# A change to a kernel

A Trainium2 kernel in raw Bass. Each change is traced through the code before it is run; then its result is given, and at the end why.

## The inputs

From the reference program:

~~~python
D_MODEL = 1024
BATCH = 1
SEQ = 256
DEPTH = 1
DEC_BATCH = 8
DEC_SEQ = 16
PAST_LEN = 512
CHUNK = 64
Q_BLOCK = 128
TOK_BLOCK = 128
EPS = 1e-6
H_A = 8
KVH_A = 2
GRP_A = H_A // KVH_A
DH_A = 64
H_IDX = 8
D_IDX = 64
TOPK_MAX = 256
H_B = 4
DK_B = 64
DV_B = 128
ROT_BASE = 10000.0
W_A = H_A * DH_A
W_B = H_B * DV_B
D_MIX = W_A + W_B
SPLIT_SIZES = (H_A * DH_A, KVH_A * DH_A, KVH_A * DH_A, H_IDX * D_IDX, D_IDX, H_IDX,
               H_B * DK_B, H_B * DK_B, H_B * DV_B, W_B)
D_IN = H_A * DH_A + 2 * KVH_A * DH_A + H_IDX * D_IDX + D_IDX + H_IDX + 2 * H_B * DK_B + H_B * DV_B + W_B
N_KEYS = 128
N_EXPERTS = N_KEYS * N_KEYS
PEER_HEADS = 8
PEER_TOPK = 16
D_PKEY = 256
D_PHALF = D_PKEY // 2
kernel_name = 'hybrid_dsa_retention_peer_stream_step'
_drawn_inputs = setup_inputs
def setup_inputs(seed: int = 0) -> dict:
    key = jax.random.key(seed)
    ks = jax.random.split(key, 16)
    def nrm(k, shape, s):
        return jax.random.normal(k, shape, jnp.float32) * s
    return {
        'x_prompt': nrm(ks[0], (BATCH, SEQ, D_MODEL), 1.0),
        'x_sample': nrm(ks[1], (DEC_BATCH, DEC_SEQ, D_MODEL), 1.0),
        'cache_attn_k': nrm(ks[2], (DEPTH, DEC_BATCH, PAST_LEN, KVH_A, DH_A), 1.0),
        'cache_attn_v': nrm(ks[3], (DEPTH, DEC_BATCH, PAST_LEN, KVH_A, DH_A), 1.0),
        'cache_idx_k': nrm(ks[4], (DEPTH, DEC_BATCH, PAST_LEN, D_IDX), 1.0),
        'state_retention': nrm(ks[5], (DEPTH, DEC_BATCH, H_B, DK_B, DV_B), 0.5),
        'ln1_g': 1.0 + nrm(ks[6], (DEPTH, D_MODEL), 0.02),
        'w_in': nrm(ks[7], (DEPTH, D_MODEL, D_IN), D_MODEL ** -0.5),
        'w_out': nrm(ks[8], (DEPTH, D_MIX, D_MODEL), D_MIX ** -0.5),
        'ln2_g': 1.0 + nrm(ks[9], (DEPTH, D_MODEL), 0.02),
        'peer_w_query': nrm(ks[10], (DEPTH, D_MODEL, PEER_HEADS * D_PKEY), D_MODEL ** -0.5),
        'peer_keys1': nrm(ks[11], (DEPTH, N_KEYS, D_PHALF), D_PHALF ** -0.5),
        'peer_keys2': nrm(ks[12], (DEPTH, N_KEYS, D_PHALF), D_PHALF ** -0.5),
        'peer_u': nrm(ks[13], (DEPTH, N_EXPERTS, D_MODEL), D_MODEL ** -0.5),
        'peer_v': nrm(ks[14], (DEPTH, N_EXPERTS, D_MODEL), PEER_HEADS ** -0.5),
        'ln_final_g': 1.0 + nrm(ks[15], (D_MODEL,), 0.02),
    }
def setup_inputs(seed=0):
    import zlib
    import numpy as np
    out = dict(_drawn_inputs(seed))
    spreads = {}
    factors = {}
    for name, (base, spread) in spreads.items():
        noise = np.random.default_rng([zlib.crc32(name.encode()), seed]).standard_normal(out[name].shape)
        drawn = base * np.exp(spread * noise) if base else spread * noise
        out[name] = jnp.asarray(drawn.astype(out[name].dtype))
    for name, factor in factors.items():
        out[name] = (out[name] * factor).astype(out[name].dtype)
    return out
~~~

## The kernel

This version passes the check below. Parts that the changes do not touch are left out, as marked.

~~~python
from contextlib import ExitStack
import numpy as np
import concourse.bass as bass
from concourse import mybir
F32 = mybir.dt.float32
BF16 = mybir.dt.bfloat16
U32 = mybir.dt.uint32
ALU = mybir.AluOpType
ACT = mybir.ActivationFunctionType
AX = mybir.AxisListType
P = 128
D = 1024
KC = D // P
TILES = 3
NTOK = TILES * P
STREAMS, STEPS, PAST = 8, 16, 512
HA, KVH, GRP, DH = 8, 2, 4, 64
HI = 8
HB, DK, DV = 4, 64, 128
# ... lines 20 to 23 left out
HP, KP, NK = 8, 16, 128
UNITS = TILES * HP
# ... lines 26 to 28 left out
RING = 2
# ... lines 30 to 33 left out
LG = [float(np.log(np.float32(1.0) - np.float32(2.0) ** np.float32(-5.0 - h))) for h in range(HB)]
def constants():
# ... lines 36 to 44 left out
    own = (t[:, None] // STEPS == np.arange(STREAMS)[None, :])
    kds = own[:, :, None] * np.exp((STEPS - 1 - t % STEPS)[:, None, None] * lg)
# ... lines 47 to 62 left out
    c["ident"] = np.eye(P)
    c["pair"] = (t[:, None] % 64 == t[None, :] % 64)
    return {k: np.ascontiguousarray(v, dtype=np.float32) for k, v in c.items()}
def build(nc, a, o):
    with ExitStack() as ctx:
# ... lines 68 to 72 left out
        ident = sb("ident", [P, P])
# ... lines 74 to 76 left out
        keysT = sb("keysT", [P, 2, NK])
        ids = sb("ids", [P, RING * KP], U32)
# ... lines 79 to 99 left out
        ps = ctx.enter_context(nc.psum_tensor("ps", [P, 8, 512], F32))
# ... lines 101 to 116 left out
        B = wtf[:, SLOT:3 * SLOT]
        C = wtf[:, 3 * SLOT:4 * SLOT]
# ... lines 119 to 159 left out
        vb = {0: vb0, 1: at(B, 7552, 512), 2: at(C, 0, 512)}
# ... lines 161 to 206 left out
        flat = [at(work, 3712 + i * 2 * KP, 2 * KP).rearrange("p (e k) -> p e k", e=2) for i in range(2)]
# ... lines 208 to 214 left out
        half_id = at(work, 3840, 32).rearrange("p (e k) -> p e k", e=2)
# ... lines 216 to 238 left out
        w_in = {n: sem("w_" + n) for n in ("kv", "qi", "qa", "vb", "qkb", "gb", "out0", "out1", "out2", "out3")}
# ... lines 240 to 268 left out
        q_twice, qz_zero, qz_set, qz_used, kz_set = (sem(n) for n in ("q_twice", "qz_zero", "qz_set", "qz_used", "kz_set"))
# ... lines 270 to 272 left out
        q_ps, q_sb, sc2_ps, topped, best_set, gexp, chosen, spread_ps, picked = (sem(n) for n in (
            "q_ps", "q_sb", "sc2_ps", "topped", "best_set", "gexp", "chosen", "spread_ps", "picked"))
# ... lines 275 to 277 left out
        chain = sem("dve_chain")
# ... lines 279 to 289 left out
        AHEAD, HURRIED, FAST = (1, 2, 15, 16), (2, 3, 7, 8, 11, 12, 16), (2, 3, 16, 17, 18)
# ... lines 291 to 303 left out
        def spread_psum(u):
            return ps[:, 5 if u else 4, 256:256 + 2 * KP]
        def own(u):
            return slice(u % RING * KP, (u % RING + 1) * KP)
        class Clock:
            now = -1
            def until(self, n):
                while self.now < n:
                    yield
# ... lines 313 to 318 left out
        def _(sp):
            sp.dma_start(x[:, 0, :], a["x"][0]).then_inc(x_in[0], 16)
            sp.dma_start(g1b, a["ln1_g"].partition_broadcast(P)).then_inc(g1_in, 16)
            sp.dma_start(ident[:], a["ident"]).then_inc(ident_in, 16)
# ... lines 323 to 330 left out
            for i, name in ((4, "qkb"), (3, "vb"), (5, "gb")):
# ... lines 332 to 336 left out
            def load_q(k):
                if k == 1:
                    sp.wait_ge(qa_ps, 3)
                elif 0 < k < 7:
                    sp.wait_ge(q_ps, [u for u in range(UNITS) if q_load(u) < k][-1] + 1)
# ... lines 342 to 410 left out
        def _(pool):
            def take_rstd(n):
                pool.wait_ge(msd, n + 1)
                pool.tensor_tensor(rstd[:, n:n + 1], ms[:, n:n + 1], half4[:, 0:1], ALU.pow).then_inc(rsd, 1)
            def group_rstd(t):
                pool.wait_ge(o_var, t + 1)
                pool.tensor_tensor(rstd4[:], veps[:], half4[:], ALU.pow).then_inc(o_rstd, 1)
            pool.memset(euler[:], float(np.e))
            pool.memset(half4[:], -0.5).then_inc(half_set, 1)
            pool.wait_ge(half_set, 1)
            for n in range(TILES):
                take_rstd(n)
            pool.wait_ge(kv_ps, TILES)
            pool.memset(wz, 0.0).then_inc(wz_zero, 1)
            group_rstd(0)
            pool.wait_ge(wout, 2)
            pool.memset(wz, 0.0).then_inc(wz_zero, 1)
            take_rstd(H2_STAT[0])
            def gate_exp(u):
                pool.wait_ge(best_set, u + 1)
                pool.tensor_tensor(ebest[:, u % 2, :], euler[:, 0:1].broadcast_to([P, KP]), below[:], ALU.pow).then_inc(gexp, 1)
            gate_exp(0)
            gates_after = {gate_after(u): u for u in range(1, UNITS)}
# ... lines 434 to 440 stand in the diff
                    pool.wait_ge(q_ps, 2)
                if SWITCH + G <= n < SWITCH + WIDE:
                    pool.wait_ge(wout, 2 * TILES)
                elif n >= G:
                    pool.wait_ge(acc, before // 2 + 1)
                pool.indirect_dma_start(row[s], None, a["uv"], bass.IndirectOffsetOnAxis(
                    ap=ids[:, own(n // KP).start + n % KP:own(n // KP).start + n % KP + 1], axis=0)).then_inc(landed[s], 16)
            def gather_last():
                first = UNITS * KP - 4
                pool.wait_ge(last_set, 1)
                half = [bass.IndirectOffsetOnAxis(ap=last_ids[:, j:j + 1], axis=0) for j in range(4)]
                quarter = bass.IndirectOffsetOnAxis(ap=last_ids[:, 4:5], axis=0)
                halves = a["uv"].rearrange("n (i d) -> (n i) d", i=2)
                quarters = a["uv"].rearrange("n (i d) -> (n i) d", i=4)
                for j in range(4):
                    s, _, before = ring(first + j)
                    pool.wait_ge(acc, before // 2 + 1)
                    pool.indirect_dma_start(row[s][:, 0:D], None, halves, half[j]).then_inc(landed[s], 16)
                for j in range(3):
                    s = ring(first + j)[0]
                    pool.indirect_dma_start(row[s][:, D:2 * D], None, halves, half[j], element_offset=D).then_inc(v_landed[j // 2], 16)
                for e in range(2):
                    s = ring(first + 3)[0]
                    pool.indirect_dma_start(row[s][:, D + e * 512:D + (e + 1) * 512], None, quarters, quarter,
                                            element_offset=D + e * 512).then_inc(v_landed[1 + e], 16)
            for n in range(UNITS * KP):
                if n < UNITS * KP - 4:
                    gather(n)
                elif n == UNITS * KP - 4:
# ... lines 470 to 479 left out
                if n == 103:
                    pool.wait_ge(same_set, 1)
                    pool.wait_ge(summed, OWN + 2)
                    pool.tensor_tensor(dmask_s, dmask_b[:, :, 0:P], same.rearrange("p (h i) -> p h i", h=1).broadcast_to([P, HB, P]),
                                       ALU.mult).then_inc(dmask_set, 1)
# ... lines 485 to 500 left out
        def _(pe):
            def mm(out, lhsT, rhs, start=True, stop=True):
                return nc.tensor.matmul(out, lhsT, rhs, start=start, stop=stop)
            def tr(out, in_, k=P):
                return nc.tensor.transpose(out, in_, ident[0:k, 0:k])
# ... lines 506 to 575 left out
            pe.wait_ge(w_in["qkb"], 16)
# ... lines 577 to 586 left out
            pe.wait_ge(w_in["vb"], 16)
# ... lines 588 to 672 left out
                pe.wait_ge(gained, e + 1)
                for c in range(4 * e, 4 * e + 4):
                    last = tr(ps[:, 3 * e, (c % 4) * P:(c % 4 + 1) * P], h2[:, c * P:(c + 1) * P])
                if e:
                    last.then_inc(h2t_ps, 1)
            def h2_t(t):
                pe.wait_ge(hready, TILES + t + 1)
                if t == 1:
                    pe.wait_ge(gb_sb, 3)
                    pe.wait_ge(mt_sb, 2)
                if t == 2:
                    pe.wait_ge(pv_sb, ATT[2] + STREAMS)
                for c in range(KC):
                    last = tr(ps[:, 3 * (c // 4), (c % 4) * P:(c % 4 + 1) * P], h2[:, c * P:(c + 1) * P])
                last.then_inc(h2t_ps, 1)
            def query_part(u, part):
                t, h = divmod(u, HP)
                if part == 0:
                    if h == 0:
                        pe.wait_ge(h2t_act, t + 1)
                        pe.wait_ge(h2t_dve, t + 1)
                    if u == 0:
                        pe.wait_ge(x1_done, 2)
# ... lines 696 to 702 stand in the diff
                    elif k == MOVED:
                        pe.wait_ge(q_moved, 4)
                    else:
                        pe.wait_ge(q_in[max(0, k - 6)], 16 * (k + 1 if k < 7 else 1))
                e, c0 = part // 4, part % 4 * 2
                for c in (c0, c0 + 1):
                    cols = slice(h % 2 * 256, h % 2 * 256 + 256)
                    head = held_q(h % 2, c) if q_load(u) == HELD else moved_q(c)[:, cols] if q_load(u) == MOVED else w_q(q_load(u))[:, c, cols]
                    last = mm(q_psum[:, e * P:(e + 1) * P], head[:, e * P:(e + 1) * P], h2T[:, c, :], c == 0, c == KC - 1)
                if part == 7:
                    last.then_inc(q_ps, 1)
            def query(u):
                for part in range(8):
                    query_part(u, part)
            def query_scores(u):
                if u == 0:
                    pe.wait_ge(keys_in, 32)
# ... lines 720 to 735 stand in the diff
                    for q in range(2):
                        last = mm(spread_psum(u)[64 * q:64 * q + 64, j * KP:(j + 1) * KP], ident[:, r],
                                  flat[u % 2].rearrange("p e (c q) -> p e q c", q=2)[:, :, q, :])
                last.then_inc(spread_ps, 1)
            def y_start(t):
                if t == 1:
                    pe.wait_ge(y_read, 1)
                if t == 2:
                    pe.wait_ge(h2r_set, 8)
                pe.wait_ge(x1_done, 2 * t + 2)
                for e in range(2):
                    last = mm(ps[:, Y_BANK[t] + e, :], ident[:], x[:, t, e * 512:(e + 1) * 512], t > 0, False)
                last.then_inc(y_init, 1)
            def add_experts(n, stop=False):
                pe.wait_ge(diagd, n + 2)
                for e in range(2):
                    if n == UNITS * KP - 4 and e == 0:
                        pe.wait_ge(v_landed[0], 32)
                    if n == UNITS * KP - 2:
                        if e == 1:
                            last.then_inc(y_half, 1)
                        pe.wait_ge(v_landed[1 + e], 16 if e else 32)
                    for j in range(2):
                        s = ring(n + j)[0]
                        last = mm(ps[64 * j:64 * j + 64, Y_BANK[n // (HP * KP)] + e, :], diag[s], row[s][:, D + e * 512:D + (e + 1) * 512], n == 0, stop)
                last.then_inc(acc, 1)
                if UNITS * KP - 12 <= n < UNITS * KP - 4:
                    for i in range(13 if n == UNITS * KP - 6 else 5):
                        mm(ps[:, 6, :], ident_bf[:], ident_bf[:].rearrange("p (g t) -> p g t", g=1).broadcast_to([P, 4, P]))
            mm(ps[:, 2, 0:P], e8[64:64 + HI, :], kiw[64:64 + HI, P:2 * P]).then_inc(w_ps, 1)
            h2_t0(0)
            index_queries(1, 6, 0, 3)
            h2_t0(1)
            index_queries(1, 6, 3, 7)
            query(0)
            index_queries(1, 6, 7, 9)
            query_scores(0)
            index_queries(1, 6, 9, 32)
            pe.wait_ge(gb_sb, 1)
            index_queries(2, 7, 0, 4)
            pe.wait_ge(qi_sb, 2)
            pe.wait_ge(wz_set, 2)
            dots_1(0)
# ... lines 779 to 785 stand in the diff
            sums_1(3)
            index_queries(2, 7, 4, 32)
            query(1)
            later_qa(0)
            query_scores(1)
            pe.wait_ge(qi_sb, 3)
            add_experts(0)
            later_qa(1)
            add_experts(2)
            pe.wait_ge(scored, 2)
            later_qa(2)
            later_qa(3)
            add_experts(4)
            clock = Clock()
            until = clock.until
            def next_queries():
                for u in range(2, UNITS):
                    yield from until(q_at(u))
                    for part in range(8):
                        query_part(u, part)
                        if part == 7 or part == 3 and u > 3 or part % 2 and u not in HURRIED:
                            yield
            def next_scores():
                for u in range(2, UNITS):
                    yield from until(scores_at(u))
                    query_scores(u)
            def next_spreads():
# ... lines 813 to 825 stand in the diff
                    if start == 32:
                        pe.wait_ge(pv_sb, 3)
                    if start == 36:
                        pe.wait_ge(vb_sb, 2)
                    if start == 42:
                        pe.wait_ge(vb_sb, 3)
                    if start == 48:
                        pe.wait_ge(gb_sb, 2)
                    natural(t, w, bank, 512, 0, 3)
                    yield
                    natural(t, w, bank, 512, 3, 6)
                    yield
                    natural(t, w, bank, 512, 6, 8).then_inc(s, 1)
            def prob_t1(c):
                pe.wait_ge(pscaled, ATT[1] + c + 1)
                if c == 1:
                    pe.wait_ge(expd, 3)
                for half, bank in enumerate((1, 2) if c == 0 else (0, 2)):
                    for j in range(4):
                        last = tr(ps[:, bank, j * P:(j + 1) * P], prob1[:, c, j, half * P:(half + 1) * P])
                    last.then_inc(pt_ps, 1)
            def values_1(c):
                pe.wait_ge(pt_sb, PT[1] + 2 * c + 2)
# ... lines 849 to 853 left out
            def retention_1():
# ... lines 855 to 870 left out
                for h in range(HB):
                    mm(ps[:, 0, h * P:(h + 1) * P], am1[:, h, P:2 * P], vb0[:, h * P:(h + 1) * P], True, False)
                    last = mm(ps[:, 0, h * P:(h + 1) * P], am1[:, h, 0:P], vb[1][:, h * P:(h + 1) * P], False, True)
# ... lines 874 to 876 left out
                for q in range(2):
                    for t in range(2):
                        kdn = kdn1 if t else kdn0
                        last = mm(ps[:, 1, q * 256:(q + 1) * 256], kdn[:, 2 * q:2 * q + 2, :],
                                  vb[t][:, q * 256:(q + 1) * 256], t == 0, t == 1)
# ... lines 882 to 905 left out
            def retention_2():
# ... lines 907 to 927 left out
                for h in range(HB):
                    mm(ps[:, 0, h * P:(h + 1) * P], am2[:, h, :], vb[2][:, h * P:(h + 1) * P], True, False)
# ... lines 930 to 935 left out
            def states_2():
                pe.wait_ge(kz_set, 4)
                pe.wait_ge(part_sb, 2)
                for q in range(4):
                    for h in range(HB):
                        last = mm(ps[:, q, h * P:(h + 1) * P], kz[q][:, h, :, :], vb[2][:, h * P:(h + 1) * P])
# ... lines 942 to 1026 left out
                    yield from until(70 if b == 4 else 56 + 3 * b)
                    if b > 0:
                        sums_2(b - 2)
                        sums_2(b - 1)
                    dots_2(b)
                    dots_2(b + 1)
                yield from until(80)
                sums_2(6)
                sums_2(7)
                yield from until(84)
                own_dots_2()
                yield from until(88)
                own_sums_2()
            def background():
                yield from attention_1()
                yield from retention_1()
                yield from until(56)
                yield from later_out(1, 3)
            def later_background():
                yield from until(78)
                h2_t(1)
                yield from until(94)
                pe.wait_ge(ret_in, 16)
                pe.wait_ge(relued, OWN + 2)
# ... lines 1051 to 1057 stand in the diff
                yield
                yield from retention_out_2(1)
                yield from until(138)
                yield from states_2()
                for b in range(STREAMS):
                    yield from until(ATT2 + 6 * b)
                    scores_2(b)
                    if b > 0:
                        prob_t2(b - 1)
                        yield from until(ATT2 + 6 * b + 4)
                        values_2(b - 1)
                yield from until(ATT2 + 6 * STREAMS)
                prob_t2(STREAMS - 1)
                yield from until(ATT2 + 6 * STREAMS + 4)
                values_2(STREAMS - 1)
                yield from until(ATT2 + 54)
                yield from later_out(2, 8)
                yield from until(ATT2 + 68)
                h2_t(2)
                yield from until(ATT2 + 74)
                pe.wait_ge(h2t_act, 3)
                pe.wait_ge(h2t_dve, 3)
                twice(2, 0, 0)
                twice(2, 1, 1)
# ... lines 1082 to 1092 left out
            for n in range(0, UNITS * KP, 2):
# ... lines 1094 to 1099 left out
        def _(act):
# ... lines 1101 to 1152 left out
            def square(n, src, scratch):
                A(scratch, src, ACT.Square, accum_out=sumsq[:, n:n + 1]).then_inc(sqd, 1)
# ... lines 1155 to 1161 left out
            def take_q(u):
# ... lines 1163 to 1165 left out
                copy(qT[:, u % 2, :, :], q_psum.rearrange("p (e t) -> p e t", e=2)).then_inc(q_sb, 1)
# ... lines 1167 to 1186 left out
            def exps_1(c):
                act.wait_ge(smax, ATT[1] + c + 1)
                banks = ((1, 2), (0, 3))[c]
                for j in range(4):
                    ins = A(prob1[:, c, j, :], ps[:, banks[j // 2], j % 2 * 256:(j % 2 + 1) * 256], ACT.Exp,
                            bias=negmax[:, 4 * c + j:4 * c + j + 1], scale=DH ** -0.5, accum_out=esum[:, 4 * c + j:4 * c + j + 1])
                ins.then_inc(expd, 1)
# ... lines 1194 to 1206 left out
            def weigh(n):
# ... lines 1208 to 1211 left out
                g = own(n // KP).start + n % KP
# ... lines 1213 to 1215 left out
            def next_queries():
                for u in range(2, UNITS):
                    yield from until(take_at(u))
                    take_q(u)
            def natural():
                for start, dst, t, bank, s, done, func in ((34, vb, 1, 3, vb_ps, vb_sb, ACT.Copy), (39, vb, 2, 2, vb_ps, vb_sb, ACT.Copy),
# ... lines 1222 to 1237 left out
                act.wait_ge(summed, CACHE + STREAMS)
                A(relu2[:, b, :], ps[:, 3 * b, :], ACT.Relu).then_inc(relued, 1)
            def relu_2(b):
                act.wait_ge(dots, CACHE + b + 1)
                if b >= 2:
                    act.wait_ge(summed, CACHE + b - 1)
                A(relu2[:, b % 2, :], ps[:, 3 * (b % 2), :], ACT.Relu).then_inc(relued, 1)
            def exp_2(b):
                act.wait_ge(smax, ATT[2] + b + 1)
                if b >= 2:
                    act.wait_ge(pt_ps, PT[2] + b - 1)
                A(prob2[:, b % 2, :], psf[:, 0:640], ACT.Exp, bias=negmax[:, 0:1], scale=DH ** -0.5,
                  accum_out=esum[:, 0:1]).then_inc(expd, 1)
            def prob_t2(b):
                act.wait_ge(pt_ps, PT[2] + b + 1)
                if b >= 1:
                    act.wait_ge(pv_ps, ATT[2] + b)
                copy(probT2, psf[:, 1024:1024 + 640]).then_inc(pt_sb, 1)
            def values_2(b):
                act.wait_ge(pv_ps, ATT[2] + b + 1)
                for k in range(KVH):
                    r = slice(64 * k, 64 * k + 64)
                    ins = copy(mixT[r, 0:GRP, b * STEPS:(b + 1) * STEPS],
# ... lines 1261 to 1269 stand in the diff
                yield from until(25)
                values_1(0)
                prob_t1(1)
                yield from until(28)
                values_1(1)
                yield from until(31)
                act.wait_ge(rt_ps, 2)
                copy(rT1, bank4(0)).then_inc(rt_sb, 1)
                yield from until(44)
                act.wait_ge(sp_ps, 1)
                for e in range(2):
                    ins = copy(snp[64 * e:64 * e + 64, :, :], ps[64 * e:64 * e + 64, 1, :].rearrange(
                        "p (q e v) -> p q e v", q=2, e=2)[:, :, e, :])
                    ins.then_inc(sp_sb, 1)
                yield from until(53)
                mix_take(1)
                for b in range(STREAMS):
                    if b == 6:
                        yield from until(73)
                        act.wait_ge(x1_done, 4)
                        square(H2_STAT[1], x[:, 1, :], h2)
                    yield from until(59 + 6 * (b // 2) + b % 2 + (2 if b in (4, 5) else 0))
                    relu_2(b)
# ... lines 1293 to 1297 left out
                yield
                own_relu_2(1)
                for i in range(1, 4):
                    yield from until(87 + 4 * i)
                    twice(1, i, 1)
                yield from until(97)
                act.wait_ge(qmask_ps, 1)
                copy(at(B, 3712, 512), ps[:, 3, :]).then_inc(qmask_set, 1)
                yield from until(100)
                act.wait_ge(rotated, 3)
                act.wait_ge(summed, CACHE + STREAMS)
                for b in range(2):
                    copy(rotq2[:, :, b, :, :], rot[2][:, 0:HB, :, :]).then_inc(q_twice, 1)
                yield from until(105)
                act.wait_ge(rt_ps, 3)
                copy(qTd, bank4(0)).then_inc(rt_sb, 1)
                act.wait_ge(rt_ps, 4)
                copy(kTs, ps[:, 1, 0:256].rearrange("p (s t) -> p s t", s=2)).then_inc(rt_sb, 1)
                yield from until(118)
                act.wait_ge(qz_used, HB)
                act.wait_ge(rotated, 3)
                for q in range(4):
                    for e in range(2):
                        for h in range(HB):
# ... lines 1322 to 1331 stand in the diff
                    act.wait_ge(ret_out, e + 1)
                    act.wait_ge(sp_out, 16)
                    copy(out_part2[e], ps[:, 1 + e, :]).then_inc(part_sb, 1)
                    for part in (2 * e, 2 * e + 1):
                        yield
                        if part == 0:
                            act.wait_ge(q_in[0], 16 * 5)
                        for c in (2 * part, 2 * part + 1):
                            ins = copy(moved_q(c), w_q(4)[:, c, :])
                        ins.then_inc(q_moved, 1)
                yield from until(147)
                act.wait_ge(qzb_zero, 1)
                for k in range(KVH):
                    r = slice(64 * k, 64 * k + 64)
                    copy(qzb[r, :, k, :, :], qaT[2][r, :, :].rearrange("p g (b t) -> p b g t", b=STREAMS)).then_inc(qzb_set, 1)
                    yield
                copy(selb, ident_bf[:].rearrange("p (b a t) -> p b a t", b=STREAMS, a=1).broadcast_to(
                    [P, STREAMS, 8, STEPS])).then_inc(sel_set, 1)
                for b in range(STREAMS):
                    yield from until(ATT2 + 5 + 6 * b)
                    exp_2(b)
                    if b > 0:
                        yield from until(ATT2 + 7 + 6 * b)
# ... lines 1355 to 1396 left out
            for n in range(UNITS * KP):
# ... lines 1398 to 1408 left out
            act.wait_ge(acc, UNITS * KP // 2)
# ... lines 1410 to 1420 left out
        def _(dve):
            V = nc.vector
            count = {}
            def then(ins, s=chain):
                key = s.name
                count[key] = count.get(key, 0) + 1
                ins.then_inc(s, 1)
                dve.wait_ge(s, count[key])
            def across(ins, s=chain):
                key = s.name
                count[key] = n = count.get(key, 0) + 1
# ... lines 1432 to 1436 left out
            def mean_square(n):
                dve.wait_ge(sqd, n + 1)
                then(V.tensor_scalar(ms[:, n:n + 1], sumsq[:, n:n + 1], 1.0 / D, EPS, ALU.mult, ALU.add), msd)
            def normed(out, n, t, gain, s):
                dve.wait_ge(rsd, n + 1)
                then(V.scalar_tensor_tensor(out, x[:, t, :], rstd[:, n:n + 1], gain, ALU.mult, ALU.mult), s)
            def set_weights(dst, c0=0, bank=2):
                then(V.tensor_tensor(
                    dst.rearrange("p (g s) -> p g s", s=144)[:, :, 0:STEPS],
                    ps[:, bank, c0:c0 + P].rearrange("p (g s) -> p g s", g=8),
                    m16[:].rearrange("p (a s) -> p a s", a=1).broadcast_to([P, 8, STEPS]), ALU.mult), wz_set)
# ... lines 1448 to 1457 left out
            def set_bias(bias, score):
                then(V.tensor_scalar(bias, score, -3.36e38, OFF, ALU.is_gt, ALU.mult), biased)
            def row_max(step, src, c, w):
                dve.wait_ge(sc_ps, step + 1)
                for i, part in enumerate(src):
                    m = w // len(src)
# ... lines 1464 to 1467 left out
                yield from across(V.tensor_scalar(negmax[:, c:c + w], rowmax[:, c:c + w], -(DH ** -0.5), None, ALU.mult), smax)
            def scale_probs(step, prob, c, w):
# ... lines 1470 to 1472 left out
                yield from across(V.tensor_tensor(prob, prob, resum[:, c:c + w].rearrange("p (j a) -> p j a", a=1).broadcast_to(shape),
                                                  ALU.mult), pscaled)
            def rotate(t, bank, cs, scratch):
                dve.wait_ge(qk_ps, t + 1)
                src = ps[:, bank, :].rearrange("p (q h e d) -> p q h e d", q=2, h=HB, e=2)
                dst = rot[t].rearrange("p (q h) e d -> p q h e d", q=2)
                prod = scratch.rearrange("p (e i h d) -> p e i h d", e=2, i=2, h=HB)
                for q in range(2):
                    for e in range(2):
                        for i in range(2):
                            tab = cs[:, i, q:q + 1, :].broadcast_to([P, HB, DK // 2])
                            ins = V.tensor_tensor(prod[:, e, i, :, :], src[:, q, :, e, :], tab, ALU.mult)
                    then(ins)
                    V.tensor_tensor(dst[:, q, :, 0, :], prod[:, 0, 0, :, :], prod[:, 1, 1, :, :], ALU.subtract)
                    ins = V.tensor_tensor(dst[:, q, :, 1, :], prod[:, 0, 1, :, :], prod[:, 1, 0, :, :], ALU.add)
                    then(ins, rotated if q else chain)
                    if q == 0:
                        yield
            def decayed(out, t):
                then(V.tensor_tensor(out, rot[t][:, HB:2 * HB, :, :].rearrange("p h e d -> p h (e d)"),
                                     kd[:, t * HB:(t + 1) * HB].rearrange("p (h a) -> p h a", a=1).broadcast_to([P, HB, DK]),
                                     ALU.mult), kdec)
            def o_stats(t, bank):
# ... lines 1496 to 1501 left out
                then(V.tensor_scalar(veps[:], mv[:, :, 1], EPS, None, ALU.add), o_var)
            def o_normed(t, bank):
                dve.wait_ge(o_rstd, t + 1)
                for h in range(HB):
                    ins = V.tensor_scalar(mixnat[t][:, h * P:(h + 1) * P], ps[:, bank, h * P:(h + 1) * P],
                                          mv[:, h, 0:1], rstd4[:, h:h + 1], ALU.subtract, ALU.mult)
                then(ins)
                dve.wait_ge(gb_sb, t + 1)
                then(V.tensor_tensor(mixnat[t], mixnat[t], gs[t], ALU.mult), o_norm)
            def add_mix(t, e):
                dve.wait_ge(wout, 2 * t + e + 1)
                if t > 0:
                    dve.wait_ge(x_in[t], 32)
                half = x[:, t, e * 512:(e + 1) * 512]
                then(V.tensor_tensor(half, ps[:, (4 + e, 1, 1 + e)[t], :], half, ALU.add), x1_done if t < 2 else chain)
                if t == 2:
                    dve.wait_ge(part_sb, 2)
                    then(V.tensor_tensor(half, half, out_part2[e], ALU.add), x1_done)
            def h2_take(t):
                dve.wait_ge(h2t_ps, t + 1)
                if t == 0:
                    dve.wait_ge(sqd, H2_STAT[0] + 1)
                if t > 0:
                    dve.wait_ge(q_ps, t * HP)
                then(V.tensor_copy(h2T[:, 4:8, :], bank4(3)), h2t_dve)
            def top16_halves(u):
                dve.wait_ge(sc2_ps, u + 1)
# ... lines 1529 to 1535 stand in the diff
                    ins = V.match_replace(out=rest[e], in_to_replace=top[:, e, 0:8], in_values=s[e], imm_value=TAKEN)
                yield from across(ins)
                for e in range(2):
                    ins = V.max(out=top[:, e, 8:16], in_=rest[e])
                yield from across(ins)
                for e in range(2):
                    ins = V.max_index(topi[:, e, 0:8], top[:, e, 0:8], s[e])
                yield from across(ins, topped)
                for e in range(2):
                    if u >= 1 and e == 1:
                        dve.wait_ge(gexp, u)
                    ins = V.max_index(topi[:, e, 8:16], top[:, e, 8:16], rest[e])
                yield from across(ins)
            def top16_pairs(u):
                then(V.tensor_copy(topf, topi))
                c4 = cand.rearrange("p (i j) -> p i j", i=KP)
                yield from across(V.tensor_tensor(c4, top[:, 0, :].rearrange("p (i a) -> p i a", a=1).broadcast_to([P, KP, KP]),
                                                  top[:, 1:2, :].broadcast_to([P, KP, KP]), ALU.add))
                then(V.max(out=best[:, 0:8], in_=cand))
                yield from across(V.match_replace(out=cand2, in_to_replace=best[:, 0:8], in_values=cand, imm_value=TAKEN))
                then(V.max(out=best[:, 8:16], in_=cand2))
                if u < HP:
                    ins = V.tensor_scalar(below[:], best, best[:, 0:1], rstd[:, H2_STAT[0]:H2_STAT[0] + 1],
                                          ALU.subtract, ALU.mult)
                else:
                    ins = V.tensor_scalar(below[:], best, best[:, 0:1], None, ALU.subtract)
                yield from across(ins, best_set)
                V.max_index(besti[:, 0:8], best[:, 0:8], cand)
                yield from across(V.max_index(besti[:, 8:16], best[:, 8:16], cand2))
            def top16_ids(u):
                V.tensor_scalar(rank[:, 0, :], besti, 4, None, ALU.logical_shift_right)
                then(V.tensor_scalar(rank[:, 1, :], besti, 15, None, ALU.bitwise_and))
                yield from across(V.tensor_copy(rankf, rank))
                yield from across(V.tensor_tensor(hot, rankf.rearrange("p e (k a) -> p e k a", a=1).broadcast_to([P, 2, KP, KP]),
                                                  iota[:].rearrange("p (e a r) -> p e a r", e=1, a=1).broadcast_to([P, 2, KP, KP]),
                                                  ALU.is_equal))
# ... lines 1572 to 1593 stand in the diff
            def top16(u):
                yield from top16_halves(u)
                yield from top16_pairs(u)
                yield from top16_ids(u)
            def whole(steps):
                for _ in steps:
                    pass
            def first_norm(t):
                mean_square(t)
                if t == 0:
                    dve.wait_ge(g1_in, 16)
                normed(hnat[:, t % 2, :], t, t, g1b, hready)
            def first_take(t):
                dve.wait_ge(ht_ps, t + 1)
                dst = hT12[:, 4:8, (t - 1) * P:t * P] if t else hT0[:, 4:8, :]
                then(V.tensor_copy(dst, bank4(2 * (t % 2) + 1)), ht_dve)
            then(V.memset(ident_bf[:], 0.0), blank)
            first_norm(0)
            first_take(0)
            first_norm(1)
            first_norm(2)
            first_take(1)
            first_take(2)
            dve.wait_ge(warmed, 1)
            dve.wait_ge(ident_in, 16)
            then(V.tensor_copy(ident_bf[:], ident[:]))
# ... lines 1620 to 1630 left out
            then(V.tensor_tensor(score0, ps[:, 3, 0:P], bar[:, 0:P], ALU.add), scored)
# ... lines 1632 to 1639 left out
            for e in range(2):
                ins = V.tensor_tensor(am0[:, e::2, :], ps[:, 3 + e, 0:2 * P].rearrange("p (h i) -> p h i", h=2),
                                      dmask_a[:, e::2, 0:P], ALU.mult)
# ... lines 1643 to 1648 left out
            for e in range(2):
                add_mix(0, e)
                half = slice(e * 512, (e + 1) * 512)
                then(V.tensor_tensor(h2[:, half], x[:, 0, half], g2b[:, half], ALU.mult), gained)
# ... lines 1653 to 1655 left out
            then(V.tensor_scalar(h2, h2, rstd[:, H2_STAT[0]:H2_STAT[0] + 1], None, ALU.mult), hready)
# ... lines 1657 to 1663 left out
            then(V.tensor_tensor(score1[:, P:2 * P], ps[:, 3, P:2 * P], bar[:, 0:P], ALU.add), scored)
# ... lines 1665 to 1669 left out
            def next_top16():
# ... lines 1671 to 1674 left out
                for u in range(2, UNITS):
# ... lines 1676 to 1679 left out
            def next_spreads():
                for u in range(1, UNITS):
# ... lines 1682 to 1695 left out
            def retention_1():
# ... lines 1697 to 1702 left out
                for e in range(2):
                    ins = V.tensor_tensor(am1[:, e::2, :], ps[:, e, :].rearrange("p (h i) -> p h i", h=2),
                                          dmask_b[:, e::2, :], ALU.mult)
# ... lines 1706 to 1730 left out
            def retention_2():
                yield from until(107)
                dve.wait_ge(qz_zero, 1)
                dve.wait_ge(qmask_set, 1)
                dve.wait_ge(dmask_set, 1)
                dve.wait_ge(rt_sb, 3)
                def set_qz(h):
                    if h >= 2:
                        dve.wait_ge(qz_used, h - 1)
                    then(V.tensor_tensor(qz[:, h % 2, :].rearrange("p (q n) -> p q n", q=4)[:, :, 0:2 * STEPS],
                                         qTd[:, h, :].rearrange("p (q n) -> p q n", q=4),
                                         qmask[:, h, :].rearrange("p (q n) -> p q n", q=4), ALU.mult), qz_set)
                set_qz(0)
                set_qz(1)
                yield from until(110)
                dve.wait_ge(s_ps, 3)
                for e in range(2):
                    ins = V.tensor_tensor(am2[:, e::2, :], ps[:, 2 + e, 0:2 * P].rearrange("p (h i) -> p h i", h=2),
                                          dmask_s[:, e::2, :], ALU.mult)
                then(ins, s_masked)
                yield from until(114)
                set_qz(2)
                set_qz(3)
# ... lines 1754 to 1760 stand in the diff
                for h in range(HB):
                    V.scalar_tensor_tensor(s0[:, :, h, :], s0[:, :, h, :], float(np.exp(STEPS * LG[h])),
                                           ps[:, 0:4, h * P:(h + 1) * P], ALU.mult, ALU.add).then_inc(ss_sb, 1)
                    if h == 1:
                        yield
            def index_2():
                yield from until(83)
                dve.wait_ge(summed, CACHE + STREAMS)
                then(V.tensor_copy(score2[:, 0:512], ps[:, 2, :]), scored)
                yield from until(92)
                dve.wait_ge(summed, OWN + 2)
                then(V.tensor_tensor(score2[:, 512:640], ps[:, 2, 0:P], bar[:, P:2 * P], ALU.add), scored)
                yield
                for r in range(0, TOPK[2], 8):
                    if r == 72:
                        yield from until(129)
                    if r == 120:
                        yield from until(145)
                    for part in range(2):
                        yield from score_round(score2, r, TOPK[2], part)
                set_bias(bias2, score2)
            def attend_2():
                for b in range(STREAMS):
# ... lines 1784 to 1816 left out
            for n in range(UNITS * KP):
# ... lines 1818 to 1821 left out
                elif n % (HP * KP) == 0:
                    dve.wait_ge(h2r_set, 4 * t)
                dve.wait_ge(landed[s], count_landed * 16)
                V.tensor_tensor_reduce(row[s][:, 0:D], row[s][:, 0:D], h2r[t][:, n % 2, :], 1.0, 0.0, ALU.mult, ALU.add,
# ... lines 1826 to 1829 left out
            then(V.tensor_scalar(half_sum[:], sumsq[:, 0:1], EPS, None, ALU.add), half_ms)
            then(V.tensor_tensor(x[:, 2, 0:512], ps[:, 0, :], gfb[:, 0:512], ALU.mult), gained)
            dve.wait_ge(sqd, Y_STAT[2] + 1)
            then(V.tensor_scalar(ms[:, last], sumsq[:, last], half_sum[:], None, ALU.add))
            dve.wait_ge(rooted, 1)
            then(V.reciprocal(rgsum[:], root[:]))
            then(V.scalar_tensor_tensor(gsum[:], ms[:, last], rgsum[:], rgsum[:], ALU.mult, ALU.mult))
            then(V.tensor_scalar(gsum[:], gsum[:], -0.5, 1.5, ALU.mult, ALU.add))
            then(V.tensor_tensor(rstd[:, last], rgsum[:], gsum[:], ALU.mult), rsd_dve)
            then(V.scalar_tensor_tensor(x[:, 2, 512:D], ps[:, 1, :], rstd[:, last], gfb[:, 512:D], ALU.mult, ALU.mult), y_out)
# ... lines 1840 to 1874 left out
    ins = {k: nc.dram_tensor(f"in_{k}", v.shape, mybir.dt.from_np(v.dtype), kind="ExternalInput").ap()
           for k, v in arrays.items()}
# ... lines 1877 to 1890 left out
~~~

## The check

Each version is built for the chip and then run in the instruction-level simulator with its race detector on. The run must end, and the outputs must be finite and agree with the reference within bounds. A version can fail by a data race, a semaphore race, a deadlock, NaN or inf, wrong values, a read of memory that it has not written, or a refusal by the build. The simulator fills memory that was never written with NaN and refuses most reads of bytes that still belong to an earlier tile.

## Change 1, to the kernel above

~~~diff
--- before.py
+++ after.py
@@ -434,7 +434,7 @@
             def gather(n):
                 s, _, before = ring(n)
                 if n % KP == 0:
-                    pool.wait_ge(picked, n // KP + 1)
+                    pool.wait_ge(picked, n // KP + 2 if n else 1)
                 if n == 4:
                     pool.wait_ge(qi_ps, 3)
                 if n == 6:
@@ -696,7 +696,7 @@
                     if u >= 1:
                         pe.wait_ge(q_sb, u)
                     if u == 1:
-                        pe.wait_ge(picked, 1)
+                        pe.wait_ge(picked, 2)
                     k = q_load(u)
                     if k == HELD:
                         pe.wait_ge(q_held, 5)
@@ -720,16 +720,23 @@
                 if u >= 1:
                     pe.wait_ge(topped, u)
                 if u >= 2:
-                    pe.wait_ge(picked, u if u - 1 in AHEAD else u - 1)
+                    pe.wait_ge(picked, u + 1 if u - 1 in AHEAD else u)
                 pe.wait_ge(q_sb, u + 1)
                 for e in range(2):
                     last = mm(sc_psum[:, e * P:(e + 1) * P], qT[:, u % 2, e, :], keysT[:, e, :])
                 last.then_inc(sc2_ps, 1)
+            def spread_first():
+                pe.wait_ge(q_sb, 1)
+                for k in range(2):
+                    pe.wait_ge(chosen, k + 1)
+                    for j in range(2):
+                        for q in range(2):
+                            last = mm(spread_psum(k)[64 * q:64 * q + 64, j * KP + k * 8:j * KP + k * 8 + 8], ident[:, 64 * j:64 * j + 64],
+                                      flat[0].rearrange("p e (c q) -> p e q c", q=2)[:, k, q, :])
+                    last.then_inc(spread_ps, 1)
             def spread_out(u):
-                pe.wait_ge(chosen, u + 1)
-                if u == 0:
-                    pe.wait_ge(q_sb, 1)
-                elif u not in AHEAD:
+                pe.wait_ge(chosen, u + 2)
+                if u not in AHEAD:
                     pe.wait_ge(topped, min(u + 2, UNITS))
                 for j in range(2):
                     r = slice(64 * j, 64 * j + 64)
@@ -779,7 +786,7 @@
             dots_1(1)
             dots_1(2)
             sums_1(0)
-            spread_out(0)
+            spread_first()
             dots_1(3)
             sums_1(1)
             sums_1(2)
@@ -813,13 +820,13 @@
                 for u in range(1, UNITS):
                     yield from until(spread_at(u))
                     spread_out(u)
-            PROJECTIONS = ((18, "qkb", 1, 3), (26, "vb", 1, 3), (32, "vb", 2, 2),
+            PROJECTIONS = ((16, "qkb", 1, 3), (26, "vb", 1, 3), (32, "vb", 2, 2),
                            (36, "gb", 1, 3), (42, "qkb", 2, 2), (48, "gb", 2, 3))
             def projections():
                 for start, name, t, bank in PROJECTIONS:
                     yield from until(start)
                     w, s = {"qkb": (w_qkb, qk_ps), "vb": (w_vb, vb_ps), "gb": (w_gb, gb_ps)}[name]
-                    if start == 18:
+                    if start == 16:
                         pe.wait_ge(expd, 3)
                     if start == 26:
                         pe.wait_ge(rotated, 2)
@@ -1051,7 +1058,7 @@
                 mm(ps[:, 3, :], qtab[:, 0:P], qtab[:, P:P + 512]).then_inc(qmask_ps, 1)
                 yield from until(102)
                 yield from retention_2()
-                yield from until(124)
+                yield from until(126)
                 mix_t(2)
                 yield from until(128)
                 yield from retention_out_2(0)
@@ -1261,9 +1268,9 @@
                                ps[r, 3, P + k * 64:P + (k + 1) * 64].rearrange("p (g t) -> p g t", g=GRP))
                 ins.then_inc(pv_sb, 1)
             def background():
+                yield from until(13)
+                exps_1(0)
                 yield from until(15)
-                exps_1(0)
-                yield
                 exps_1(1)
                 yield from until(22)
                 prob_t1(0)
@@ -1322,10 +1329,10 @@
                             col = (2 + 2 * q + e) * HB + h
                             ins = A(kz[q][:, h, e, :], rot[2][:, HB + h, :, :].rearrange("p e d -> p (e d)"), ACT.Copy,
                                     scale=kd[:, col:col + 1])
-                        if e == 0 or q == 3:
-                            yield
-                    ins.then_inc(kz_set, 1)
-                yield from until(126)
+                        if e == 1:
+                            ins.then_inc(kz_set, 1)
+                        yield
+                yield from until(128)
                 mix_take(2)
                 for e in range(2):
                     yield from until(132 + 4 * e)
@@ -1529,7 +1536,7 @@
                 s = [sc_psum[:, e * P:(e + 1) * P] for e in range(2)]
                 for e in range(2):
                     if u >= 1 and e == 1:
-                        dve.wait_ge(chosen, u)
+                        dve.wait_ge(chosen, u + 1)
                     ins = V.max(out=top[:, e, 0:8], in_=s[e])
                 yield from across(ins)
                 for e in range(2):
@@ -1572,22 +1579,26 @@
                 yield from across(V.tensor_tensor(hot, hot, topf.rearrange("p e (a r) -> p e a r", a=1).broadcast_to([P, 2, KP, KP]),
                                                   ALU.mult))
                 yield from across(V.tensor_reduce(half_id, hot, AX.X, ALU.add))
-                V.scalar_tensor_tensor(flat[u % 2][:, 0, :], half_id[:, 0, :], float(NK), half_id[:, 1, :], ALU.mult, ALU.add).then_inc(chain, 1)
-                count[chain.name] += 1
+                V.scalar_tensor_tensor(flat[u % 2][:, 0, :], half_id[:, 0, :], float(NK), half_id[:, 1, :], ALU.mult, ALU.add).then_inc(chain if u else chosen, 1)
+                if u:
+                    count[chain.name] += 1
                 dve.wait_ge(gexp, u + 1)
                 then(V.tensor_reduce(gsum[:], ebest[:, u % 2, :], AX.X, ALU.add))
                 then(V.reciprocal(rgsum[:], gsum[:]))
                 V.tensor_scalar(flat[u % 2][:, 1, :], ebest[:, u % 2, :], rgsum[:], None, ALU.mult).then_inc(chosen, 1)
                 yield
             def spread_take(u):
-                dve.wait_ge(spread_ps, u + 1)
+                dve.wait_ge(spread_ps, u + 2 if u else 1)
                 src = spread_psum(u).rearrange("p (j e c) -> p e c j", j=2, e=2)
-                V.tensor_copy(ids[:, own(u)].rearrange("p (c j) -> p c j", j=2), src[:, 0, :, :])
-                if u >= 1:
-                    dve.wait_ge(picked, u)
+                ins = V.tensor_copy(ids[:, own(u)].rearrange("p (c j) -> p c j", j=2), src[:, 0, :, :])
+                if u == 0:
+                    ins.then_inc(picked, 1)
+                    dve.wait_ge(spread_ps, 2)
+                    src = spread_psum(1).rearrange("p (j e c) -> p e c j", j=2, e=2)
+                dve.wait_ge(picked, u + 1)
                 V.tensor_copy(gates[:, own(u)].rearrange("p (c j) -> p c j", j=2), src[:, 1, :, :]).then_inc(picked, 1)
                 if u == UNITS - 1:
-                    dve.wait_ge(picked, UNITS)
+                    dve.wait_ge(picked, UNITS + 1)
                     four = ids[:, own(u).start + KP - 4:own(u).start + KP]
                     V.tensor_scalar(last_ids[:, 0:4], four, 1, None, ALU.logical_shift_left)
                     then(V.tensor_scalar(last_ids[:, 4:5], four[:, 3:4], 2, None, ALU.logical_shift_left), last_set)
@@ -1754,7 +1765,7 @@
                 yield from until(118)
                 dve.wait_ge(qz_used, HB)
                 o_stats(2, 0)
-                yield from until(121)
+                yield from until(123)
                 o_normed(2, 0)
                 yield from until(143)
                 dve.wait_ge(ss_ps, 1)
~~~

### Trace

1. The hunks, in order.
- Pool `gather`: the `picked` target becomes `n // KP + 2 if n else 1`.
- PE `query_part`, u=1: `picked` goes from 1 to 2.
- PE `query_scores`, u>=2: `picked` target up by one.
- PE: new `spread_first` writes banks 4 and 5, waits `chosen` 1 and 2, and increments `spread_ps` twice. `spread_out` waits `chosen` u+2.
- PE call replaced. "qkb" projection (bank 3) moves from 18 to 16. `mix_t(2)` moves from 124 to 126.
- ACT: `exps_1(0)` moves from 15 to 13, and `exps_1(1)` from one step after 15 to 15. The `kz_set` increments and yields are reshaped. `mix_take(2)` moves from 126 to 128.
- DVE: `top16_halves` waits `chosen` u+1. For u=0 `flat` ids increment `chosen` instead of `chain`. `spread_take` splits for u=0. `o_normed(2, 0)` moves from 121 to 123.

2. Semaphore totals. Unit 0 gives `chosen` 1 (ids) and 2 (gates), and unit u gives u+2. `spread_ps` is 2 after unit 0 and u+2 after unit u. `picked` is 1 after ids of unit 0, 2 after its gates, 3 for unit 1, and 25 for unit 23, since UNITS=24. Checks: `spread_out(1)` waits `chosen` 3; `spread_take(1)` waits `spread_ps` 3; `spread_take(23)` waits `spread_ps` 25 and `picked` 24, then UNITS+1=25. Gather n=16 waits `picked` 3, and n=368 waits 25. The conditional parses as (n//KP+2) if n else 1, so n=0 waits 1. `query_scores(2)` waits 3, because 1 is in AHEAD; `query_scores(4)` waits 4, formerly 3. Except at n=0, all these waits are shifted by exactly one.

3. `chain` accounting. For u=0 the `scalar_tensor_tensor` no longer increments `chain`, and `count[chain.name] += 1` is under `if u`. The next `then` expects exactly one more, so no count is lost.

4. Can PE's wait for `chosen` 1 be met by the second increment? Both come from DVE, whose queue the Trainium skill (TensorE page) calls strict FIFO. The second sits behind two `then` waits on later instructions. The passing code also lets a wait at `rt_sb` 3 stand beside a following same-engine increment to 4. On `picked`, DVE waits 1 before issuing the gates copy, so those two are ordered outright.

5. Layout of `spread_first`. The old output took 16 columns at j*16, ordered e*8+c. The new one writes 8 columns at j*16+k*8 from `flat[0]` with e=k, shape [64 outputs, 8], and lhsT `ident[:, 64j:64j+64]`. For k=0, columns 0..7 and 16..23 of the bank 4 window are written on both partition halves. For k=1, columns 8..15 and 24..31 of the bank 5 window. DVE reads `src[:, 0]` from bank 4 and `src[:, 1]` from bank 5: exactly the written columns. The unwritten columns are never read.

6. Is `flat[0]` raced? At k=0 PE reads e=0 while DVE may write e=1, sixteen other columns. k=1 waits `chosen` 2. Unit 2 reuses `flat[0]`, but `spread_take(0)` has waited `spread_ps` 2 by then, if its printed scheduling place precedes unit 2; the driver lines are left out and unchanged.

7. Bank conflicts, which the Trainium skill (PSUM page) makes an error even at other addresses of one bank and quadrant. k=0 in bank 4: `q_sb` 1 covers ACT's copy out of `q_psum`. While DVE copies ids from bank 4, PE's k=1 targets bank 5. What else touches bank 5? `add_mix(0, 1)` reads it, and `query(0)` earlier on PE waited `x1_done` 2. The old `topped` waits for bank 5 spreads suggest `sc_psum` is there; DVE's unit 0 reads of it precede `chosen` 2 on the same queue.

8. What stops PE from overwriting or colliding with the gates read in bank 5? `query_scores(1)` has no own `picked` wait for u=1. `query(1)` stands before it and now waits `picked` 2 in part 0, which comes only after the gates copy. That closes both banks 4 and 5.

9. Gates readers. ACT `weigh` reads `gates`; its waits are left out. Pool may now start gather 0 at `picked` 1, before gates are written. Does ACT's read still follow the write? The product needs the DVE dot, issued behind `spread_take(0)`, and a wait on a later DVE instruction is what the kernel relies on elsewhere, as in `rotate`, where one `then` covers several products. The exact wait in `weigh` is not shown; the dot dependence is the plausible closure.

10. Does the split deadlock? DVE waits `spread_ps` 2; PE needs `chosen` 2, which needs `gexp` 1, which Pool issues in `gate_exp(0)` before any gather. DVE issued the gates `tensor_scalar` before `spread_take(0)`. No cycle.

11. Projection at 16: it writes bank 3 after `expd` 3, so ACT's reads of banks 0 and 3 in `exps_1(1)` are done. ACT issues that at 15, before 16, and the waited value is unchanged. `prob_t1` uses banks 1, 2 and 0, 2. The matching `if start == 16` keeps the wait attached. `exps_1(0)` at 13 needs `smax` from DVE and scores from PE. If PE issued these scores only at 14 or later, `add_experts(14)` would want `diagd` 16 from a blocked ACT. The start of `attention_1` is left out, so this remains a residual risk, not a finding.

12. `kz`: the old loop incremented after each q; the new one at e==1, four in total with `states_2` waiting 4. Eight yields from 118 end near 126, below 128. At 128 PE may wait for the mix copy; ACT reaches it needing only `mix_t(2)`, issued by PE at 126, and DVE's norm at 123. Even if `weigh(128)` comes first, it depends on gathers whose slots were freed by earlier `acc`. `retention_out_2(0)` still leads ACT's `until(132)`. No wait is dropped.

13. Weighing: counts agree everywhere printed. The riskiest new access is the gates window in bank 5, closed by `pe.wait_ge(picked, 2)` in `query_part`. The remaining doubt is the clock shift of `exps_1(0)` against unprinted lines. A pass is the forecast.

Verdict before the run: it passes the check (chance of passing: 82 in 100).

### Result

The version passed the check. It also gave the right result on a Trainium2 chip.

## Why change 1 passed

A near version failed with a data race:

~~~text
PsumBankConflict: PSUM bank conflict (core 0): DVE READ(ps) and the earlier PE WRITE(ps) both use PSUM bank 4, partitions 0-31, and nothing orders them: the earlier instruction is PE instruction #311 and engine DVE is only synchronized with PE instructions through #308.
Prior Instruction I-2190 :  PE Matmult out=[dt.float32@ps_set+2328:[[4096, 64], [1, 8]]] in=[dt.float32@work_set+3728:[[4128, 128], [2, 8]], dt.float32@ident_set+64:[[128, 128], [1, 64]]] start_tensor_calc=True stop_tensor_calc=True tile_size=(128, 64) tile_position=(0, 0) 
[cut]
~~~

From that version to this one:

~~~diff
--- before.py
+++ after.py
@@ -732,5 +732,5 @@
                     for j in range(2):
                         for q in range(2):
-                            last = mm(spread_psum(0)[64 * q:64 * q + 64, j * KP + k * 8:j * KP + k * 8 + 8], ident[:, 64 * j:64 * j + 64],
+                            last = mm(spread_psum(k)[64 * q:64 * q + 64, j * KP + k * 8:j * KP + k * 8 + 8], ident[:, 64 * j:64 * j + 64],
                                       flat[0].rearrange("p e (c q) -> p e q c", q=2)[:, k, q, :])
                     last.then_inc(spread_ps, 1)
@@ -1595,4 +1595,5 @@
                     ins.then_inc(picked, 1)
                     dve.wait_ge(spread_ps, 2)
+                    src = spread_psum(1).rearrange("p (j e c) -> p e c j", j=2, e=2)
                 dve.wait_ge(picked, u + 1)
                 V.tensor_copy(gates[:, own(u)].rearrange("p (c j) -> p c j", j=2), src[:, 1, :, :]).then_inc(picked, 1)
~~~

The easiest place to break is the early ids copy. After `spread_ps` 1, DVE runs `V.tensor_copy(ids[...], src[:, 0, :, :])` out of bank 4, while PE waits only for `chosen` 2 before its second group of matmuls. Nothing orders that group with the copy. `spread_psum(k)` keeps them apart: k=0 gives `ps[:, 4, 256:288]` and k=1 gives bank 5. DVE then waits `spread_ps` 2 and takes the gates from `spread_psum(1)`.

The near version wrote `spread_psum(0)` for both. Its message names a PE write at `ps_set+2328`. That is 4*512 + 256 + 24, or bank 4 with j=1, k=1. The input `work_set+3728` is 3712 + 16, the gates half of `flat[0]`. The DVE instruction is not identified; it is likely the ids copy, whose wait reaches PE only through #308, while the write is #311. The columns are disjoint, but the message counts by bank and partitions. The Trainium skill's PSUM page says likewise that two engines on one bank and quadrant collide even at disjoint columns.

Before later query work, `pe.wait_ge(picked, 2)` in `query_part` waits for the gates copy. The shifted counts of `chosen`, `spread_ps` and `picked` agree in the printed lines. The simulator check and the chip run both passed.

The trace in hindsight. The forecast was right. Step 7 decided it: "While DVE copies ids from bank 4, PE's k=1 targets bank 5" is exactly the separation whose absence failed the near version. Step 13 ranks the bank 5 gates window as riskiest, whereas the near run failed on bank 4. Step 6 leaned on unprinted driver lines, step 7 on the unprinted place of `sc_psum`, step 9 on the unprinted waits of `weigh`, and step 11 on the unprinted start of `attention_1`. The pass settles for this build and run that `exps_1(0)` at 13 does not hang and that no race was reported on the gates; it does not show which line orders `weigh`.

To carry over. When one PSUM result is split so that another engine reads the first part while TensorE writes the second, check that the parts lie in different banks or that a wait orders them; disjoint columns in one bank and quadrant are not enough.
